# A change to a kernel

A Trainium2 kernel in raw Bass. Each change is traced through the code before it is run; then its result is given, and at the end why.

## The inputs

From the reference program:

~~~python
D_MODEL = 1024
BATCH = 1
SEQ = 512
DEPTH = 2
GRID_W = 64
CTX_LEN = 256
N_Q_HEADS = 8
N_KV_HEADS = 2
GROUP = N_Q_HEADS // N_KV_HEADS
HEAD_DIM = 64
ATTN_WIDTH = N_Q_HEADS * HEAD_DIM
KV_WIDTH = N_KV_HEADS * HEAD_DIM
CONV_WIDTH = D_MODEL - ATTN_WIDTH
IN_WIDTH = ATTN_WIDTH + 2 * KV_WIDTH + 2 * CONV_WIDTH
CONV_KERNEL = 31
CONV_PAD = CONV_KERNEL // 2
WINDOW = 128
BLOCK_Q = 128
SPAN = BLOCK_Q + 2 * WINDOW
D_FF = -(-8 * D_MODEL // (3 * 256)) * 256
ROPE_BASE = 10000.0
ROPE_HALF = HEAD_DIM // 2
ROPE_FREQS = HEAD_DIM // 4
EPS = 1e-6
NEG_INF = -1e30
SCALE = HEAD_DIM ** -0.5
kernel_name = "hybrid_swa_conformer_dit"
_drawn_inputs = setup_inputs
def setup_inputs(seed: int = 0) -> dict:
    key = jax.random.key(seed)
    ks = jax.random.split(key, 20)
    f32 = jnp.float32
    nrm = lambda k, shape, s: jax.random.normal(k, shape, f32) * s
    return {
        "x": nrm(ks[0], (BATCH, SEQ, D_MODEL), 1.0),
        "c": nrm(ks[1], (BATCH, D_MODEL), 1.0),
        "ctx": nrm(ks[2], (BATCH, CTX_LEN, D_MODEL), 1.0),
        "c_ctx": nrm(ks[3], (D_MODEL,), 1.0),
        "w_ada": nrm(ks[4], (DEPTH, D_MODEL, 6 * D_MODEL), D_MODEL ** -0.5),
        "b_ada": nrm(ks[5], (DEPTH, 6 * D_MODEL), 0.02),
        "g_mix": 1.0 + nrm(ks[6], (DEPTH, D_MODEL), 0.05),
        "w_in": nrm(ks[7], (DEPTH, D_MODEL, IN_WIDTH), D_MODEL ** -0.5),
        "attn_sink": nrm(ks[8], (DEPTH, N_Q_HEADS), 1.0),
        "w_dw": nrm(ks[9], (DEPTH, CONV_KERNEL, CONV_WIDTH), CONV_KERNEL ** -0.5),
        "b_dw": nrm(ks[10], (DEPTH, CONV_WIDTH), 0.02),
        "ln_g": 1.0 + nrm(ks[11], (DEPTH, CONV_WIDTH), 0.05),
        "ln_b": nrm(ks[12], (DEPTH, CONV_WIDTH), 0.02),
        "g_attn_out": 1.0 + nrm(ks[13], (DEPTH, ATTN_WIDTH), 0.05),
        "g_conv_out": 1.0 + nrm(ks[14], (DEPTH, CONV_WIDTH), 0.05),
        "w_out": nrm(ks[15], (DEPTH, D_MODEL, D_MODEL), D_MODEL ** -0.5),
        "g_ffn": 1.0 + nrm(ks[16], (DEPTH, D_MODEL), 0.05),
        "w_gate_up": nrm(ks[17], (DEPTH, D_MODEL, 2 * D_FF), D_MODEL ** -0.5),
        "w_down": nrm(ks[18], (DEPTH, D_FF, D_MODEL), D_FF ** -0.5),
        "g_final": 1.0 + nrm(ks[19], (D_MODEL,), 0.05),
    }
def setup_inputs(seed=0):
    import zlib
    import numpy as np
    out = dict(_drawn_inputs(seed))
    spreads = {}
    factors = {'attn_sink': 8.0, 'b_dw': 3.931, 'ln_b': 5.275}
    for name, (base, spread) in spreads.items():
        noise = np.random.default_rng([zlib.crc32(name.encode()), seed]).standard_normal(out[name].shape)
        drawn = base * np.exp(spread * noise) if base else spread * noise
        out[name] = __import__('jax').numpy.asarray(drawn.astype(out[name].dtype))
    for name, factor in factors.items():
        out[name] = (out[name] * factor).astype(out[name].dtype)
    return out
~~~

## The kernel

This version passes the check below. Parts that the changes do not touch are left out, as marked.

~~~python
import math
from contextlib import ExitStack
import numpy as np
import concourse.bass as bass
from concourse import mybir
F32, F32R, BF16 = mybir.dt.float32, mybir.dt.float32r, mybir.dt.bfloat16
ALU, ACT, AX = mybir.AluOpType, mybir.ActivationFunctionType, mybir.AxisListType
P = 128
D = 1024
DT = D // P
DEPTH = 2
N, L = 512, 256
T = N + L
TB, NB, LB = T // P, N // P, L // P
HEADS, KV, HD = 8, 2, 64
GRP = HEADS // KV
AW = HEADS * HD
CW = D - AW
CT = CW // P
TAPS = 31
PAD = TAPS // 2
HC = N + 2
HW = HC + L + 2
# ... lines 24 to 28 left out
SCALE = HD ** -0.5
MASKED = -1e30
MODS = 6
AG = 3
AGW = MODS * D // AG
CC = N + PAD
# ... lines 35 to 51 left out
FIRST, USES = {}, {}
# ... lines 53 to 74 left out
        self.engine, self.sem, self.n = engine, sem, 0
# ... lines 76 to 79 left out
def hybrid_backbone(nc, xT, params, w_ada, w_conv, w_mix, w_out, w_gu, w_dn0, w_dn1, w_dn2,
                    rope, ident_in, masks_in, out):
    with ExitStack() as ctx:
        def sb(name, shape, dt=F32):
            return ctx.enter_context(nc.sbuf_tensor(name, shape, dt))
        def sem(name):
            return ctx.enter_context(nc.semaphore(name))
# ... lines 87 to 96 left out
        ssum = sb("ssum", [P, T])
        sq = [sb(f"sq{j}", [P, T]) for j in range(2)]
        tmp = [sb(f"tmp{j}", [P, T]) for j in range(2)]
        act_out = sb("act_out", [P, T])
        rs = sb("inv_root", [P, T])
        shifted = sb("shift_product", [P, 2, 2])
# ... lines 103 to 107 left out
        mod = sb("mod", [P, DEPTH, MODS * DT, 2])
# ... lines 109 to 112 left out
        ident = sb("ident", [P, P])
        identb = sb("identb", [P, P], BF16)
        maskb = sb("maskb", [P, 2, P], BF16)
        mean_col = sb("mean_col", [P, 2])
        ones = sb("ones", [P, P])
        pick = sb("pick_stream", [P, 2, 32])
        per_tok = sb("per_tok", [P, 2, TB])
        mx = sb("row_max", [P, 4])
        nmax = sb("neg_max", [P, 4])
        nsink = sb("nsink", [P, DEPTH, HEADS])
        esink = sb("esink", [P, 4])
        psums = sb("psums", [P, 4])
        eps = sb("eps", [P, 1])
        sum_mark = sb("sum_mark", [P, 1])
        with ExitStack() as h_scope:
            hH = h_scope.enter_context(nc.sbuf_tensor("h_high", [P, DT, HW], F32R))
            hL = h_scope.enter_context(nc.sbuf_tensor("h_low", [P, DT, HW], F32R))
            with ExitStack() as s:
                z = s.enter_context(nc.sbuf_tensor("z_padded", [P, CT, ZW], F32))
                cv = s.enter_context(nc.sbuf_tensor("conv", [P, CT, T], F32))
                K2 = s.enter_context(nc.sbuf_tensor("k_stacked", [P, KV, 2, T], F32R))
                Q2 = s.enter_context(nc.sbuf_tensor("q_stacked", [P, HEADS, T], F32R))
            with ExitStack() as s:
                conv_high = s.enter_context(nc.sbuf_tensor("conv_high", [P, CT, ZW], F32R))
                conv_low = s.enter_context(nc.sbuf_tensor("conv_low", [P, CT, T], F32R))
                s.enter_context(nc.sbuf_tensor("gap_k_stacked", [P, KV * 2 * T], F32))
                attn_high = s.enter_context(nc.sbuf_tensor("attn_high", [P, CT, T], F32R))
                attn_low = s.enter_context(nc.sbuf_tensor("attn_low", [P, CT, T], F32R))
            with ExitStack() as s:
                s.enter_context(nc.sbuf_tensor("gap_z_conv", [P, CT * (ZW + T)], F32))
                s.enter_context(nc.sbuf_tensor("gap_k", [P, KV * 2 * T + HEADS * T - 2 * SH * RW], F32))
# ... lines 144 to 146 left out
            with ExitStack() as s:
                s.enter_context(nc.sbuf_tensor("gap_conv", [P, CT * (ZW + T)], F32))
                ada_in_u = s.enter_context(nc.sbuf_tensor("ada_in_u", [P, AGW], F32))
            with ExitStack() as s:
                s.enter_context(nc.sbuf_tensor("gap_ff", [P, 2 * max(CHUNKS) * T], F32))
# ... lines 152 to 155 left out
        with ExitStack() as s:
            prob = s.enter_context(nc.sbuf_tensor("prob", [P, 3, 5 * P], F32))
            V = s.enter_context(nc.sbuf_tensor("v_tokens", [P, TB, KV * HD], F32))
            s.enter_context(nc.sbuf_tensor("gap", [P, CT * HW - 5 * P * 3 - TB * KV * HD], F32))
            aT = s.enter_context(nc.sbuf_tensor("attn_out", [P, CT, T], F32))
            s.enter_context(nc.sbuf_tensor("gap2", [P, CT * (HW - T)], F32))
            PT = s.enter_context(nc.sbuf_tensor("probT", [P, 2, 5, GRP, P], F32))
        bank = ctx.enter_context(nc.psum_tensor("banks", [P, 8, 512], F32))
        wide = bank[:].rearrange("p b n -> p (b n)")
        ADA, SMALL, BC, PTB = 4, 5, 6, 4
        probs = [prob[:, 0, :], prob[:, 1, :], prob[:, 2, :], act_out[:, 0:5 * P]]
        def score_place(u, keys):
            at = 1024 * (u % 2) + (P if len(keys) == 5 else 0)
# ... lines 169 to 174 left out
        zr_in = [sem(f"z_shifted_in{j}") for j in range(2)]
        y_out = sem("out_stored")
        w_high, w_low = sem("w_high_ready"), sem("w_low_ready")
        gemm = sem("gemm_tile_done")
        slot_free = [sem(f"slot_read_out{j}") for j in range(2)]
        consts, cond_ok, casts_ok, nsink_ok = sem("constants_set"), sem("cond_ready"), sem("casts_ready"), sem("neg_sink_ready")
        ada_mm, ada_rowed = sem("ada_unit_done"), sem("ada_rows_copied")
        ada_read = sem("ada_tile_added")
        ada_tr, ada_cols = sem("ada_rows_transposed"), sem("ada_columns_ready")
        sum_ok, tok_mm, tok_root = sem("feature_sum_ready"), sem("token_mean_done"), sem("token_root_done")
        diag_ok, bc_ok = sem("diagonal_ready"), sem("stat_broadcast_done")
        sq_ok, sq_used = sem("square_ready"), sem("square_added")
        high_ok, h_ok, rs_ok = sem("h_high_ready"), sem("h_tile_ready"), sem("inv_root_ready")
        sh_high, sh_ok, sh_out = sem("shift_high_ready"), sem("shift_ready"), sem("gated_tile_ready")
# ... lines 189 to 195 stand in the diff
        pt_ps, pt_ok = sem("prob_transposed"), sem("probT_ready")
        pv_ok, a_ok = sem("pv_done"), sem("attn_group_ready")
        ln_d, ln_y, ln_s = sem("conv_centred"), sem("conv_scaled"), sem("conv_silu_done")
        conv_sum, conv_hi, conv_lo = sem("conv_sum_ready"), sem("conv_high_ready"), sem("conv_low_ready")
        an_ok = sem("attn_normalised")
        ff_high, ff_low = sem("ff_high_ready"), sem("ff_low_ready")
        y_ok = sem("out_tile_ready")
        dve_self, pool_self = sem("dve_self"), sem("pool_self")
        def col(name, i, layer=0):
            o = (layer * LAYER_COLS if name not in ("g_final", "cond") else 0) + OFF[name] + i
            return par[:, o:o + 1]
        def streams(context):
            return [(0, N, 0)] + ([(N, T, 1)] if context else [])
        def hcols(a, b):
            return slice(a, b) if a < N else slice(a + HC - N, b + HC - N)
        def mod_cols(context):
            return [(0, 0, N), (1, HC, HW)] if context else [(0, 0, N // 2), (1, N // 2, HC)]
# ... lines 213 to 222 left out
        STATS = [(l, s) for l in range(DEPTH) for s in ("n1", "mean", "var", "cn", "an", "n2")] + [(DEPTH, "n1")]
        sum_index = {s: i for i, s in enumerate([s for s in STATS if s[1] in ("n1", "an", "n2")])}
        conv_sum_index = {s: i for i, s in enumerate([s for s in STATS if s[1] in ("mean", "var", "cn")])}
        stat_index = {s: i for i, s in enumerate(STATS)}
# ... lines 227 to 239 left out
        group_index = {g: i for i, g in enumerate(groups)}
        ADA_IN = {(0, "u"): 1, (0, "qkv"): 2, (0, "gu0"): 3, (0, "gu1"): 4, (0, "dn1"): 5}
# ... lines 242 to 245 left out
        def gates_before(layer, where):
            return layer * (CT + FT) + (CT if where == "gu" else 0)
        def ada_units(layer, name, block):
# ... lines 249 to 256 stand in the diff
                place = k % 2
                uses[place] += 1
                second = {ADA_IN[0, "u"]: ada_in_u[:], ADA_IN[0, "qkv"]: ada_in_qkv}.get(g, ada_in_ff[:])
# ... lines 260 to 317 left out
        def _(pe):
# ... lines 319 to 334 left out
            def ada_turn(g):
                pe.wait_ge(ada_rowed, g + 1)
                for j in range(4):
                    last = nc.tensor.transpose(bank[:, SMALL, P * j:P * j + P], ada_row[g][:, P * j:P * j + P], ident[:])
                last.then_inc(ada_tr, 1)
# ... lines 340 to 344 left out
            def stat_tokens(key, blocks):
                sum_ready(key)
                width = mean_col[:, 0:1] if key[1] in ("n1", "n2") else mean_col[:, 1:2]
                for b in range(blocks):
                    last = mm(bank[:, SMALL, b:b + 1], ssum[:, P * b:P * b + P], width, start=True, stop=True)
                last.then_inc(tok_mm, 1)
            def stat_broadcast(key, blocks):
                if key[1] == "mean":
                    sum_ready(key)
                    pe.wait_ge(conv_ok, (CT - 1) * (key[0] + 1))
                    lat, con = ssum[:, 0:N], ssum[:, N:T]
                else:
                    pe.wait_ge(diag_ok, root_index[key] + 1)
                    if key[1] == "cn":
                        pe.wait_ge(a_ok, group_index[key[0], len(queries(key[0])) - 1] + 1)
                    if key[1] == "an":
                        pe.wait_ge(rs_ok, rs_index[key[0], "cn"] + 1)
                    lat, con = scratch[:, 0:N], scratch[:, N:T]
                last = mm(bank[:, BC, 0:N], ones[:], lat, start=True, stop=True)
                if blocks > NB:
                    last = mm(bank[:, BC + 1, 0:L], ones[:], con, start=True, stop=True)
                last.then_inc(bc_ok, 1)
# ... lines 367 to 380 left out
            def gemm_block(layer, name, i, j, ktiles, rhsH, rhsL, cols, ready=None, after=()):
                pe.wait_ge(w_low, i * 2 + (2 * FIRST[layer, name] + j + 1))
                if not isinstance(i, int) or USES[layer, name] + i > 0:
                    pe.wait_ge(slot_free[j], i + USES[layer, name])
                tile_product(j, 0, j, ktiles, rhsH, rhsL, 0, cols, ready, after)
# ... lines 386 to 446 left out
            def attention(layer, blocks):
                qs = queries(layer)
                order = [(q, i) for q in range(len(qs)) for i in range(GRP)]
                unit0 = GRP * group_index[layer, 0]
                def scores(n):
                    q, i = order[n]
# ... lines 453 to 462 stand in the diff
                    parts, at = [], first
                    for tiles in KEY_TILES[b]:
                        parts += [(at, P * len(tiles), Q2[:, g * GRP + i, P * b:P * b + P],
                                   key_columns(K2[:, g, part, :], tiles)) for part in range(2)]
                        at += P * len(tiles)
                    if b < NB:
                        place, m0, m1 = MASK_AT[b][0], *MASK_AT[b][1:]
                        parts.append((first + P * place, P * (m1 - m0), identb[:],
                                      maskb[:, m0:m1, :].rearrange("p m t -> p (m t)")))
                    in_bank = [at // 512 for at, *_ in parts]
                    for m, (at, w, lhs, rhs) in enumerate(parts):
                        last = mm(wide[:, at:at + w], lhs, rhs, start=in_bank[m] not in in_bank[:m],
                                  stop=in_bank[m] not in in_bank[m + 1:], skip_group_check=True)
                    last.then_inc(s_ok, 1)
                def turn(n):
# ... lines 478 to 486 left out
                    last.then_inc(pt_ps, 1)
                def values(q, m):
                    g, b, keys = qs[q]
                    n = group_index[layer, q]
                    if m == 0:
                        pe.wait_ge(pt_ok, GRP * (n + 1))
                        if q == 0:
                            pe.wait_ge(rs_ok, rs_index[layer, "var"] + 1)
                        if n >= 2:
                            pe.wait_ge(a_ok, n - 1)
                    for odd in range(2):
                        last = mm(bank[HD * odd:HD * odd + HD, BC + n % 2, 0:2 * P], V[:, keys[m], HD * g:HD * g + HD],
                                  PT[:, n % 2, m, 2 * odd:2 * odd + 2, :].rearrange("p h q -> p (h q)"),
# ... lines 500 to 515 stand in the diff
                        scores(n + 4)
                    if n >= GRP:
                        q = n // GRP - 1
                        for m in range(len(qs[q][2])):
# ... lines 520 to 532 left out
            for layer in range(DEPTH):
                context = layer == 0
                blocks = TB if context else NB
                pe.wait_ge(sh_ok, 2 * layer + 1)
                phase(layer, "u", DT, hH, hL, mod_cols(context), (h_ok, h_index[layer, "n1"]),
# ... lines 538 to 545 stand in the diff
                            ada_unit(u)
                        if ("qkv", 2 * i + j) in CONV_AFTER:
# ... lines 548 to 557 stand in the diff
                out_phase(layer, "oa", blocks)
                pe.wait_ge(sh_ok, 2 * layer + 2)
                for c, tiles in enumerate(CHUNKS):
                    phase(layer, f"gu{c}", DT, hH, hL, mod_cols(context), (h_ok, h_index[layer, "n2"]) if c == 0 else None,
# ... lines 562 to 566 left out
        def _(act):
            f = nc.scalar.activation
            def split_high(layer, name, i, j):
                step = 4 if name in ("oa", "ob") else 2
                done = 2 * USES[layer, name] + (2 * j + 2 if step == 4 else j + 1)
                act.wait_ge(gemm, i * step + done)
                act.wait_ge(raw_in[j], i * 16 + 16 * (FIRST[layer, name] + 2))
                k = ktiles_after(layer, name, i)
                f(wH[j][:, 0:k, :], raw[j][:, 0:k, :], ACT.Copy).then_inc(w_high, 1)
# ... lines 576 to 579 left out
            def square(series, layer, k, src):
                n = sq_index[layer, series] + k
                if n >= 2:
                    act.wait_ge(sq_used, n - 1)
                w = src.shape[-1]
                f(sq[n % 2][:, 0:w], src, ACT.Square).then_inc(sq_ok, 1)
            def root(key, blocks):
                act.wait_ge(tok_mm, root_index[key] + 1)
                f(per_tok[:, 0, 0:blocks], bank[:, SMALL, 0:blocks], ACT.Sqrt, bias=eps[:]).then_inc(tok_root, 1)
            def copy_root(key, width):
                act.wait_ge(bc_ok, stat_index[key] + 1)
                f(rs[:, 0:width], wide[:, 512 * BC:512 * BC + width], ACT.Copy).then_inc(rs_ok, 1)
# ... lines 592 to 599 left out
            def ada_rows(g):
# ... lines 601 to 603 left out
                f(ada_row[g], bank[:, ADA, :], ACT.Copy).then_inc(ada_rowed, 1)
            def ada_after(layer, name):
                if (layer, name) in ADA_IN and name in ON_PE:
                    ada_rows(ADA_IN[layer, name])
            def conv_copy(layer, k, width):
# ... lines 609 to 618 stand in the diff
                        f(cv[:, k, 0:width], z[:, k, 0:width], ACT.Silu, bias=col("ln_b", k, layer),
                          scale=col("ln_g", k, layer)).then_inc(ln_s, 1)
                elif n in (8, 9, 10, 11):
# ... lines 622 to 624 left out
                elif n in (12, 13, 14, 15):
                    k = n - 12
                    f(conv_high[:, k, 0:width], cv[:, k, 0:width], ACT.Copy, scale=col("g_conv", k, layer)).then_inc(conv_hi, 1)
            def attention(layer, width):
                qs = queries(layer)
                order = [(q, i) for q in range(len(qs)) for i in range(GRP)]
                unit0 = GRP * group_index[layer, 0]
                def exponential(n):
                    u, (q, i) = unit0 + n, order[n]
                    w, c = P * len(qs[q][2]), u % 4
                    act.wait_ge(max_ok, u + 1)
                    if u >= 4:
                        act.wait_ge(pt_ps, u - 3)
                    f(probs[u % 4][:, 0:w], score_place(u, qs[q][2]), ACT.Exp,
                      bias=nmax[:, c:c + 1], scale=SCALE, accum_out=psums[:, c:c + 1])
                    f(esink[:, c:c + 1], col("sink", qs[q][0] * GRP + i, layer), ACT.Exp,
                      bias=nmax[:, c:c + 1]).then_inc(exp_ok, 1)
                def prob_turned(n):
                    u, (q, i) = unit0 + n, order[n]
                    group = group_index[layer, q]
                    if n >= 2 * GRP:
                        act.wait_ge(pv_ok, group - 1)
                    w = len(qs[q][2])
# ... lines 648 to 660 stand in the diff
            act.wait_ge(consts, 5)
            f(cond[:, :, 0:2], par[:, OFF["cond"]:OFF["cond"] + 2 * DT].rearrange("p (k v) -> p k v", v=2),
              ACT.Silu).then_inc(cond_ok, 1)
# ... lines 664 to 669 left out
            f(maskb[:].rearrange("p m t -> p (m t)"), act_out[:, 0:2 * P], ACT.Copy).then_inc(casts_ok, 1)
# ... lines 671 to 679 left out
            for layer in range(DEPTH):
# ... lines 681 to 685 left out
                for i in range(PAIRS_OF["u"]):
# ... lines 687 to 690 left out
                    act.wait_ge(slot_free[1], USES[layer, "u"] + i + 1)
                    if CT * layer + i:
                        act.wait_ge(z_ok, CT * layer + i)
                    for a, b, v in streams(context):
                        last = f(act_out[:, a:b], tmp[1][:, a:b], ACT.Sigmoid, bias=shifted[:, 1, v:v + 1])
# ... lines 696 to 727 stand in the diff
                act.wait_ge(a_ok, group_index[layer, len(queries(layer)) - 1] + 1)
                for k in range(CT):
                    square("an", layer, k, aT[:, k, 0:width])
                copy_root((layer, "cn"), width)
                for t in range(DT):
# ... lines 733 to 736 left out
                    if t == 5:
                        for k in range(CT):
                            act.wait_ge(an_ok, CT * layer + k + 1)
                            f(attn_high[:, k, 0:width], aT[:, k, 0:width], ACT.Copy).then_inc(high_ok, 1)
# ... lines 741 to 799 left out
        def _(dve):
            chain = Chain(dve, dve_self)
            tt, stt, ts = nc.vector.tensor_tensor, nc.vector.scalar_tensor_tensor, nc.vector.tensor_scalar
            def f32(ap):
                return ap.bitcast(F32)
            def split_low(layer, name, i, j):
                dve.wait_ge(w_high, i * 2 + (2 * FIRST[layer, name] + j + 3))
                k = ktiles_after(layer, name, i)
                tt(wL[j][:, 0:k, :], raw[j][:, 0:k, :], f32(wH[j][:, 0:k, :]), ALU.subtract).then_inc(w_low, 1)
            def add_square(series, layer, k, width):
                n = sq_index[layer, series] + k
                dve.wait_ge(sq_ok, n + 1)
                if k:
                    dve.wait_ge(sq_used, n)
                    tt(ssum[:, 0:width], ssum[:, 0:width], sq[n % 2][:, 0:width], ALU.add).then_inc(sq_used, 1)
                else:
                    nc.vector.tensor_copy(ssum[:, 0:width], sq[n % 2][:, 0:width]).then_inc(sq_used, 1)
            def sum_done(series, layer, tiles):
                dve.wait_ge(sq_used, sq_index[layer, series] + tiles)
                nc.vector.tensor_copy(mx[:, 0:1], ssum[:, 0:1]).then_inc(sum_ok, 1)
            def diagonal(key, blocks):
                n = root_index[key] + 1
                dve.wait_ge(tok_root, n)
                chain.link(nc.vector.reciprocal(per_tok[:, 1, 0:blocks], per_tok[:, 0, 0:blocks]))
                for b in range(blocks):
                    last = ts(diag[:, b, :], ident[:], per_tok[:, 1, b:b + 1], None, ALU.mult)
                last.then_inc(diag_ok, 1)
# ... lines 827 to 838 left out
            def scale_product(slot, context):
                src, like = product(slot, context)
                nc.vector.tensor_copy(shifted[:, slot, :], shift_cols(slot))
                tt(like(tmp[slot]), src, like(rs), ALU.mult).then_inc(slot_free[slot], 1)
            def ada_columns(g):
                layer, gg = g // AG, g % AG
# ... lines 845 to 851 left out
                if gg != 1:
                    which = gg // 2
                    vec = 1 if gg == 0 else 4
                    o = layer * LAYER_COLS + OFF["g_mix" if which == 0 else "g_ffn"]
                    for v in range(2):
                        last = stt(out=gain[:, layer, which, :, v], in0=mod[:, layer, vec * DT:(vec + 1) * DT, v],
                                   scalar=1.0, in1=par[:, o:o + DT], op0=ALU.add, op1=ALU.mult)
                    chain.link(last)
                nc.vector.tensor_copy(mx[:, 1:2], mod[:, layer, 16 * gg, 0:1]).then_inc(ada_cols, 1)
            def ada_after(layer, name):
                if (layer, name) in ADA_IN:
                    ada_columns(ADA_IN[layer, name])
            def ada_multiply(unit):
                g, k = unit
# ... lines 866 to 878 left out
            def update(layer, slot, use, gate, t, context):
                dve.wait_ge(slot_free[slot], use)
# ... lines 881 to 884 left out
                last.then_inc(slot_free[slot], 1)
            def gate_out(layer, name, t, context):
                n = DT * layer + t
                dve.wait_ge(gemm, 2 * USES[layer, name] + t + 1)
                if n >= 2:
                    dve.wait_ge(x_added, n - 1)
                for a, b, v in streams(context):
# ... lines 892 to 901 stand in the diff
                    dve.wait_ge(s_ok, u + 1)
                    nc.vector.reduce_max(mx[:, c:c + 1], score_place(u, qs[q][2]), AX.X).then_inc(row_ok, 1)
                def neg_max(n):
                    u, (q, i) = unit0 + n, order[n]
# ... lines 906 to 909 left out
                def add_sink(n):
                    u, c = unit0 + n, (unit0 + n) % 4
                    dve.wait_ge(exp_ok, u + 1)
                    tt(psums[:, c:c + 1], psums[:, c:c + 1], esink[:, c:c + 1], ALU.add).then_inc(sink_ok, 1)
# ... lines 914 to 922 left out
                def group_out(q):
                    (g, b, _), n = qs[q], group_index[layer, q]
                    dve.wait_ge(pv_ok, n + 1)
                    nc.vector.tensor_copy(aT[:, 2 * g:2 * g + 2, P * b:P * b + P],
# ... lines 927 to 933 stand in the diff
                        row_max(n + 4)
                    if 0 <= n + 2 < len(order):
                        invert(n + 2)
                    if n + 4 < len(order):
# ... lines 938 to 943 stand in the diff
                        stt(out=conv_low[:, k, 0:width], in0=cv[:, k, 0:width], scalar=col("g_conv", k, layer),
                            in1=f32(conv_high[:, k, 0:width]), op0=ALU.mult, op1=ALU.subtract).then_inc(conv_lo, 1)
                    if n % GRP == 0 and n >= 2 * GRP:
# ... lines 947 to 960 stand in the diff
                if context:
                    ts(r[:, N:T], r[:, N:T], shifted[:, j, 1:2], None, ALU.add)
                stt(out=rot[:, 0:N], in0=rot[:, 0:N], scalar=shifted_rot[:, 0:1], in1=sinT[:], op0=ALU.add, op1=ALU.mult)
# ... lines 964 to 969 stand in the diff
                ts(nsink[:, layer, :], par[:, o:o + HEADS], -1.0, None, ALU.mult).then_inc(nsink_ok, 1)
            for k in range(DT):
# ... lines 972 to 976 left out
            for j in range(2):
                dve.wait_ge(w_high, j + 1)
                tt(wL[j][:], raw[j][:], f32(wH[j][:]), ALU.subtract).then_inc(w_low, 1)
# ... lines 980 to 983 left out
            for layer in range(DEPTH):
# ... lines 985 to 989 left out
                def taps(first, last):
                    if first == 0:
                        dve.wait_ge(zpad, layer + 1)
                    for j in range(first, last):
                        for a, b, v in streams(context):
                            at = (CC if v else 0) + j
# ... lines 996 to 1004 left out
                def u_pair(i):
# ... lines 1006 to 1011 left out
                    dve.wait_ge(gemm, 2 * use + 2)
                    scale_product(1, context)
                    split_low(layer, "u", i, 1)
                    dve.wait_ge(slot_free[0], use + 1)
                    dve.wait_ge(gate_ok, i + gates_before(layer, "u") + 1)
                    for a, b, v in streams(context):
                        at = PAD if a == 0 else CC + PAD
                        last = stt(out=z[:, i, at:at + b - a], in0=tmp[0][:, a:b], scalar=shifted[:, 0, v:v + 1],
                                   in1=act_out[:, a:b], op0=ALU.add, op1=ALU.mult)
                    last.then_inc(z_ok, 1)
                    dve.wait_ge(z_ok, CT * layer + i + 1)
                for i in range(PAIRS_OF["u"]):
# ... lines 1024 to 1064 stand in the diff
                    add_square("an", layer, k, width)
                sum_done("an", layer, CT)
                dve.wait_ge(rs_ok, rs_index[layer, "cn"] + 1)
                for t in range(DT):
# ... lines 1069 to 1073 left out
                    if t == 4:
                        dve.wait_ge(bc_ok, stat_index[layer, "an"] + 1)
                        for k in range(CT):
                            stt(out=aT[:, k, 0:width], in0=aT[:, k, 0:width], scalar=col("g_attn", k, layer),
                                in1=wide[:, 512 * BC:512 * BC + width], op0=ALU.mult, op1=ALU.mult).then_inc(an_ok, 1)
# ... lines 1079 to 1253 left out
    blocks = np.stack([np.concatenate([w[:, P * k:P * k + P, o:o + P] for k in ks], axis=2)
                       for o, ks in zip(outs, k_tiles)], axis=1)
# ... lines 1256 to 1265 left out
def host_constants():
# ... lines 1267 to 1274 left out
    rope = np.stack([np.cos(ang), sign * np.sin(ang)]).astype(np.float32)
    q, k = np.arange(P)[:, None], np.arange(P)[None, :]
    masks = np.concatenate([np.where(k >= q, 0.0, MASKED), np.where(k <= q, 0.0, MASKED)], axis=1).astype(np.float32)
    return rope, np.eye(P, dtype=np.float32), masks
def kernel(**inputs):
# ... lines 1280 to 1288 left out
        table.append(a["w_dw"][l][:, 0:P].T)
    table.append(cols(a["g_final"]))
# ... lines 1291 to 1297 stand in the diff
    w_out = np.ascontiguousarray(wo.transpose(0, 3, 1, 2, 4, 5).reshape(DEPTH, 2, 4, P, 2 * CT * P))
    gu = [o for i in range(FT) for o in (P * i, D_FF + P * i)]
# ... lines 1300 to 1305 left out
    rope, ident, masks = host_constants()
# ... lines 1307 to 1319 left out
~~~

## The check

Each version is built for the chip and then run in the instruction-level simulator with its race detector on. The run must end, and the outputs must be finite and agree with the reference within bounds. A version can fail by a data race, a semaphore race, a deadlock, NaN or inf, wrong values, a read of memory that it has not written, or a refusal by the build. The simulator fills memory that was never written with NaN and refuses most reads of bytes that still belong to an earlier tile. The race detector takes semaphore waits and drains, with what follows from them, as order. Queue order serves between TensorE's matmuls and transposes, except in the row-tile case below; on another engine it does not order a compute instruction's write after an earlier compute instruction's read, whatever the distance. It also counts as data races, when nothing orders them, two engines on one PSUM bank and 32-partition quadrant, reads included; two matmuls from different row tiles of one tiling mode into one bank and quadrant; and two Pool instructions in which different Q7 cores both read or both write the same 16 partitions, the cores being counted from each operand's start partition. A wait on an engine's compute instruction covers its earlier compute instructions. Most reads of SBUF or PSUM bytes last written under another tensor's name are refused, padding included.

## Change 1, to the kernel above

~~~diff
--- before.py
+++ after.py
@@ -189,7 +189,8 @@
         x_added, gate_ok, z_ok, ff_ok = sem("x_tile_added"), sem("gate_ready"), sem("z_ready"), sem("ff_product_ready")
         conv_mm, conv_ok, zpad = sem("conv_sums_done"), sem("conv_tile_copied"), sem("z_padding_zero")
         conv0_ok = sem("conv_tile0_ready")
-        r_ok, qk_high, qk_ok = sem("rope_done"), sem("qk_high_ready"), sem("qk_ready")
+        r_ok, qk_high, q_ok = sem("rope_done"), sem("qk_high_ready"), sem("q_ready")
+        k_low, k_ok = sem("k_low_ready"), sem("k_ready")
         v_ok, v_tr, v_ready = sem("v_copied"), sem("v_transposed"), sem("v_ready")
         s_ok, max_ok, exp_ok, prob_ok = sem("scores_done"), sem("max_ready"), sem("exp_ready"), sem("prob_ready")
         row_ok, sink_ok, recip_ok = sem("row_max_ready"), sem("sink_added"), sem("inv_sum_ready")
@@ -249,8 +250,11 @@
             if (layer, name) not in ADA_IN:
                 return []
             blocks = 2 * PAIRS_OF[name]
-            at = (0, 1, 1, 2, 3, 3, 4, 5) if name == "qkv" else [blocks // DT * k for k in range(DT)]
+            at = (0, 1, 1, 2, 2, 3, 3, 4) if name == "qkv" else [blocks // DT * k for k in range(DT)]
             return [(ADA_IN[layer, name], k) for k in range(DT) if at[k] == block]
+        V_TILE, LAST_Q = 4, 5
+        ROPE_INDEX = {0: 0, 1: 1, 2: 2, 3: 3, LAST_Q: 4}
+        TURNED_BY_DVE = (8, 9)
         ADA_PLACES, uses, last_use = {}, [0, 0], [(ada_mm, DT), (ada_mm, DT)]
         for g in range(1, 2 * AG):
             for k in range(DT):
@@ -453,10 +457,13 @@
                     g, b, keys = qs[q]
                     u = unit0 + n
                     if n == 0:
-                        pe.wait_ge(qk_ok, 5 * (layer + 1))
+                        pe.wait_ge(k_ok, layer + 1)
+                        pe.wait_ge(q_ok, CT * layer + 2)
                         pe.wait_ge(conv_ok, (CT - 1) * (layer + 1))
-                        for j in range(2):
-                            pe.wait_ge(slot_free[j], USES[layer, "ob"])
+                    if n < 2:
+                        pe.wait_ge(slot_free[n], USES[layer, "ob"])
+                    if i == 0 and q == len(qs) // 2:
+                        pe.wait_ge(q_ok, CT * (layer + 1))
                     if u >= 2:
                         pe.wait_ge(exp_ok, u - 1)
                     first = 1024 * (u % 2) + (P if len(keys) == 5 else 0)
@@ -500,16 +507,21 @@
                                   start=(m == 0), stop=(m == len(keys) - 1), tile_position=(0, HD * odd))
                     if m == len(keys) - 1:
                         last.then_inc(pv_ok, 1)
-                scores(0)
+                turn_last = layer == 0
+                gemm_block(layer, "qkv", 2, 1, DT, hH, hL, mod_cols(blocks == TB),
+                           after=[(0, lambda: stat_tokens((layer, "var"), blocks)), (4, lambda: scores(0))])
+                if turn_last:
+                    ada_turn(ADA_IN[layer, "qkv"])
+                scores(1)
+                stat_broadcast((layer, "var"), blocks)
+                scores(2)
                 pe.wait_ge(v_ok, layer + 1)
                 pe.wait_ge(ada_cols, AG * (layer + 1))
                 for b in range(TB):
                     last = nc.tensor.transpose(wide[:, 512 * PTB + P * b:512 * PTB + P * b + P],
-                                               tmp[1][:, P * b:P * b + P], ident[:])
+                                               tmp[0][:, P * b:P * b + P], ident[:])
                 last.then_inc(v_tr, 1)
-                for n in range(1, 4):
-                    scores(n)
-                stat_broadcast((layer, "var"), blocks)
+                scores(3)
                 for n in range(len(order)):
                     turn(n)
                     if n + 4 < len(order):
@@ -538,8 +550,10 @@
                       (layer, "n1") if layer else None, TB)
                 for i in range(PAIRS_OF["qkv"]):
                     for j in range(2):
+                        if 2 * i + j == LAST_Q:
+                            break
                         turn = i + j == 0 and (layer, "qkv") in TURN_IN
-                        keys_or_values = 2 * i + j in (0, 5)
+                        keys_or_values = 2 * i + j in (0, V_TILE)
                         gemm_block(layer, "qkv", i, j, DT, hH, hL, mod_cols(context or keys_or_values),
                                    after=[(DT - 1, lambda: ada_turn(TURN_IN[layer, "qkv"]))] if turn else ())
                         for u in ada_units(layer, "qkv", 2 * i + j):
@@ -548,10 +562,6 @@
                             conv_tile(layer, CONV_AFTER["qkv", 2 * i + j])
                         if 2 * i + j == 1:
                             stat_broadcast((layer, "mean"), blocks)
-                        if 2 * i + j == 4:
-                            stat_tokens((layer, "var"), blocks)
-                if (layer, "qkv") in ADA_IN:
-                    ada_turn(ADA_IN[layer, "qkv"])
                 attention(layer, blocks)
                 stat_tokens((layer, "cn"), blocks)
                 out_phase(layer, "ob", blocks)
@@ -609,10 +619,16 @@
                 act.wait_ge(conv_mm, (CT - 1) * layer + k)
                 f(cv[:, k, 0:width], wide[:, 512 * BC:512 * BC + width], ACT.Identity, bias=col("b_dw", k, layer))\
                     .then_inc(conv_ok, 1)
+            def q_high(layer, t, width):
+                head, j = 2 * (ROPE_INDEX[t] - 1), t % 2
+                act.wait_ge(r_ok, 5 * layer + ROPE_INDEX[t] + 1)
+                f(Q2[0:HD, head, 0:width], tmp[j][0:HD, 0:width], ACT.Copy)
+                f(Q2[HD:P, head + 1, 0:width], tmp[j][HD:P, 0:width], ACT.Copy).then_inc(qk_high, 1)
             def conv_norm(layer, n, width):
-                if n == 0:
-                    act.wait_ge(slot_free[1], USES[layer, "ob"])
-                    copy_root((layer, "var"), width)
+                if n in (0, 1):
+                    split_high(layer, "qkv", 2, n)
+                elif n == 5:
+                    q_high(layer, LAST_Q, width)
                 elif n == 7:
                     for k in range(CT):
                         act.wait_ge(ln_y, CT * layer + k + 1)
@@ -648,13 +664,17 @@
                     act.wait_ge(pt_ps, u + 1)
                     f(PT[:, group % 2, 0:w, i % 2 * 2 + i // 2, :],
                       wide[:, 512 * PTB:512 * PTB + P * w].rearrange("p (k q) -> p k q", k=w), ACT.Copy).then_inc(pt_ok, 1)
-                act.wait_ge(v_tr, layer + 1)
-                f(V[:], wide[:, 512 * PTB:512 * PTB + T].rearrange("p (t c) -> p t c", t=TB), ACT.Copy).then_inc(v_ready, 1)
                 for n in range(-3, len(order)):
-                    if n >= 0:
+                    if n >= 0 and n not in TURNED_BY_DVE:
                         prob_turned(n)
                     if n + 3 < len(order):
                         exponential(n + 3)
+                    if n == -2:
+                        act.wait_ge(slot_free[1], USES[layer, "ob"])
+                        copy_root((layer, "var"), width)
+                        act.wait_ge(v_tr, layer + 1)
+                        f(V[:], wide[:, 512 * PTB:512 * PTB + T].rearrange("p (t c) -> p t c", t=TB), ACT.Copy)\
+                            .then_inc(v_ready, 1)
                     if n >= 0:
                         conv_norm(layer, n, width)
             act.wait_ge(par_in, 16)
@@ -696,32 +716,31 @@
                     last.then_inc(gate_ok, 1)
                 ada_after(layer, "u")
                 conv_copy(layer, 2, width)
-                for i in range(3):
-                    for j in range(2):
-                        split_high(layer, "qkv", i, j)
-                        t = 2 * i + j
-                        if 0 < t < 5:
-                            act.wait_ge(r_ok, 5 * layer + t + 1)
-                            f(Q2[0:HD, 2 * t - 2, 0:width], tmp[j][0:HD, 0:width], ACT.Copy)
-                            f(Q2[HD:P, 2 * t - 1, 0:width], tmp[j][HD:P, 0:width], ACT.Copy).then_inc(qk_high, 1)
-                        elif t == 0:
-                            act.wait_ge(r_ok, 5 * layer + t + 1)
-                            for g in range(KV):
-                                for half in range(2):
-                                    last = f(K2[HD * half:HD * half + HD, g, 0, :], tmp[0][HD * g:HD * g + HD, :], ACT.Copy)
-                            last.then_inc(qk_high, 1)
-                            conv_copy(layer, CT - 1, width)
-                        else:
-                            act.wait_ge(slot_free[1], USES[layer, "qkv"] + 3)
-                            for a, b, v in streams(True):
-                                last = f(tmp[1][:, a:b], tmp[1][:, a:b], ACT.Identity, bias=shifted[:, 1, v:v + 1])
-                            last.then_inc(v_ok, 1)
-                        if t == 2:
-                            for k in range(CT):
-                                act.wait_ge(ln_d, CT * layer + k + 1)
-                                square("var", layer, k, z[:, k, 0:width])
-                        if t == 4:
-                            root((layer, "var"), blocks)
+                for t in range(V_TILE):
+                    split_high(layer, "qkv", t // 2, t % 2)
+                    if t == 2:
+                        for k in range(CT):
+                            act.wait_ge(ln_d, CT * layer + k + 1)
+                            square("var", layer, k, z[:, k, 0:width])
+                    if t:
+                        q_high(layer, t, width)
+                    else:
+                        act.wait_ge(r_ok, 5 * layer + 1)
+                        for g in range(KV):
+                            for half in range(2):
+                                last = f(K2[HD * half:HD * half + HD, g, 0, :], tmp[0][HD * g:HD * g + HD, :], ACT.Copy)
+                        last.then_inc(qk_high, 1)
+                        conv_copy(layer, CT - 1, width)
+                        act.wait_ge(k_low, layer + 1)
+                        for g in range(KV):
+                            other = HD * (1 - g)
+                            last = f(K2[other:other + HD, g, 1, :], K2[HD * g:HD * g + HD, g, 1, :].bitcast(F32), ACT.Copy)
+                        last.then_inc(k_ok, 1)
+                act.wait_ge(slot_free[0], USES[layer, "qkv"] + 3)
+                for a, b, v in streams(True):
+                    last = f(tmp[0][:, a:b], tmp[0][:, a:b], ACT.Identity, bias=shifted[:, 0, v:v + 1])
+                last.then_inc(v_ok, 1)
+                root((layer, "var"), blocks)
                 ada_after(layer, "qkv")
                 attention(layer, width)
                 root((layer, "cn"), blocks)
@@ -892,10 +911,18 @@
                     last = stt(out=tmp[t % 2][:, a:b], in0=bank[:, 2 * (t % 2) + (a >= N), 0:b - a],
                                scalar=mod[:, layer, 2 * DT + t, v:v + 1], in1=rs[:, a:b], op0=ALU.mult, op1=ALU.mult)
                 last.then_inc(slot_free[t % 2], 1)
-            def attention(layer, width):
+            def attention(layer, width, context):
                 qs = queries(layer)
                 order = [(q, i) for q in range(len(qs)) for i in range(GRP)]
                 unit0 = GRP * group_index[layer, 0]
+                def prob_turned(n):
+                    u, (q, i) = unit0 + n, order[n]
+                    group, w = group_index[layer, q], len(qs[q][2])
+                    dve.wait_ge(pv_ok, group - 1)
+                    dve.wait_ge(pt_ps, u + 1)
+                    nc.vector.tensor_copy(PT[:, group % 2, 0:w, i % 2 * 2 + i // 2, :],
+                                          wide[:, 512 * PTB:512 * PTB + P * w].rearrange("p (k q) -> p k q", k=w))\
+                        .then_inc(pt_ok, 1)
                 def row_max(n):
                     u, (q, _) = unit0 + n, order[n]
                     c = u % 4
@@ -927,7 +954,11 @@
                                           bank[:, BC + n % 2, 0:2 * P].rearrange("p (h q) -> p h q", h=2)).then_inc(a_ok, 1)
                 row_max(0)
                 neg_max(0)
+                rope_product(layer, LAST_Q, context)
+                ada_after(layer, "qkv")
                 for n in range(-3, len(order)):
+                    if n in TURNED_BY_DVE:
+                        prob_turned(n)
                     if 0 <= n + 2 < len(order):
                         add_sink(n + 2)
                     if n + 4 < len(order):
@@ -938,6 +969,13 @@
                         neg_max(n + 4)
                     if 0 <= n + 2 < len(order):
                         divide(n + 2)
+                    if n in (1, 2):
+                        split_low(layer, "qkv", 2, n - 1)
+                    if n == 3:
+                        dve.wait_ge(bc_ok, stat_index[layer, "var"] + 1)
+                        rope_turn(layer, LAST_Q, context)
+                    if n == 6:
+                        q_low(layer, LAST_Q, width)
                     if n in (16, 17, 18, 19):
                         k = n - 16
                         dve.wait_ge(conv_hi, CT * layer + k + 1)
@@ -947,14 +985,19 @@
                         group_out(n // GRP - 2)
                 group_out(len(qs) - 2)
                 group_out(len(qs) - 1)
-            def rope(layer, t, j, context, split):
+            def rope_product(layer, t, context):
+                dve.wait_ge(gemm, 2 * USES[layer, "qkv"] + t + 1)
+                if t == 2:
+                    dve.wait_ge(k_low, layer + 1)
+                elif t > 2:
+                    dve.wait_ge(q_ok, CT * layer + t - 2)
+                scale_product(t % 2, context)
+            def rope_turn(layer, t, context):
                 turned = [(m + FREQS) % 32 for m in range(32)]
+                j = t % 2
                 r, rot = tmp[j], scratch
-                dve.wait_ge(gemm, 2 * USES[layer, "qkv"] + t + 1)
                 if layer + t:
-                    dve.wait_ge(r_ok, 5 * layer + t)
-                scale_product(j, split)
-                split_low(layer, "qkv", t // 2, j)
+                    dve.wait_ge(r_ok, 5 * layer + ROPE_INDEX[t])
                 dve.wait_ge(slot_free[j], USES[layer, "qkv"] + t // 2 + 1)
                 nc.vector.stream_shuffle(shifted_rot[:], shifted[:, j, :], turned)
                 chain.link(nc.vector.stream_shuffle(rot[:, 0:N], r[:, 0:N], turned))
@@ -964,6 +1007,12 @@
                 chain.link(stt(out=r[:, 0:N], in0=r[:, 0:N], scalar=shifted[:, j, 0:1], in1=cosT[:], op0=ALU.add,
                                op1=ALU.mult))
                 tt(r[:, 0:N], r[:, 0:N], rot[:, 0:N], ALU.add).then_inc(r_ok, 1)
+            def q_low(layer, t, width):
+                head, j = 2 * (ROPE_INDEX[t] - 1), t % 2
+                dve.wait_ge(qk_high, 5 * layer + ROPE_INDEX[t] + 1)
+                tt(Q2[HD:P, head, 0:width], tmp[j][0:HD, 0:width], f32(Q2[0:HD, head, 0:width]), ALU.subtract)
+                tt(Q2[0:HD, head + 1, 0:width], tmp[j][HD:P, 0:width], f32(Q2[HD:P, head + 1, 0:width]),
+                   ALU.subtract).then_inc(q_ok, 1)
             dve.wait_ge(par_in, 16)
             for layer in range(DEPTH):
                 o = layer * LAYER_COLS + OFF["sink"]
@@ -1024,41 +1073,30 @@
                     u_pair(i)
                     if i:
                         taps(10 * i - 5, 10 * i + (i == 3))
-                for i in range(3):
-                    for j in range(2):
-                        t = 2 * i + j
-                        if 0 < t < 5:
-                            rope(layer, t, j, context, context)
-                            dve.wait_ge(qk_high, 5 * layer + t + 1)
-                            tt(Q2[HD:P, 2 * t - 2, 0:width], tmp[j][0:HD, 0:width], f32(Q2[0:HD, 2 * t - 2, 0:width]),
-                               ALU.subtract)
-                            tt(Q2[0:HD, 2 * t - 1, 0:width], tmp[j][HD:P, 0:width], f32(Q2[HD:P, 2 * t - 1, 0:width]),
-                               ALU.subtract).then_inc(qk_ok, 1)
-                        elif t == 0:
-                            rope(layer, t, j, True, True)
-                            dve.wait_ge(qk_high, 5 * layer + t + 1)
-                            for g in range(KV):
-                                for half in range(2):
-                                    last = tt(K2[HD * half:HD * half + HD, g, 1, :], tmp[0][HD * g:HD * g + HD, :],
-                                              f32(K2[HD * g:HD * g + HD, g, 0, :]), ALU.subtract)
-                            last.then_inc(qk_ok, 1)
-                        else:
-                            dve.wait_ge(gemm, 2 * USES[layer, "qkv"] + t + 1)
-                            dve.wait_ge(qk_ok, 5 * layer + 4)
-                            scale_product(1, True)
-                            split_low(layer, "qkv", i, j)
-                        if t == 1:
-                            ada_after(layer, "u")
-                            dve.wait_ge(bc_ok, stat_index[layer, "mean"] + 1)
-                            for k in range(CT):
-                                for a, b, _v in streams(context):
-                                    last = stt(out=z[:, k, a:b], in0=wide[:, 512 * BC + a:512 * BC + b], scalar=-1.0 / CW,
-                                               in1=cv[:, k, a:b], op0=ALU.mult, op1=ALU.add)
-                                last.then_inc(ln_d, 1)
-                        if t == 4:
-                            diagonal((layer, "var"), blocks)
-                ada_after(layer, "qkv")
-                attention(layer, width)
+                for t in range(V_TILE):
+                    rope_product(layer, t, context or t == 0)
+                    split_low(layer, "qkv", t // 2, t % 2)
+                    if t > 1:
+                        q_low(layer, t - 1, width)
+                    rope_turn(layer, t, context or t == 0)
+                    if t == 0:
+                        dve.wait_ge(qk_high, 5 * layer + 1)
+                        for g in range(KV):
+                            own = slice(HD * g, HD * g + HD)
+                            last = tt(K2[own, g, 1, :], tmp[0][own, :], f32(K2[own, g, 0, :]), ALU.subtract)
+                        last.then_inc(k_low, 1)
+                    if t == 1:
+                        ada_after(layer, "u")
+                        dve.wait_ge(bc_ok, stat_index[layer, "mean"] + 1)
+                        for k in range(CT):
+                            for a, b, _v in streams(context):
+                                last = stt(out=z[:, k, a:b], in0=wide[:, 512 * BC + a:512 * BC + b], scalar=-1.0 / CW,
+                                           in1=cv[:, k, a:b], op0=ALU.mult, op1=ALU.add)
+                            last.then_inc(ln_d, 1)
+                rope_product(layer, V_TILE, True)
+                q_low(layer, V_TILE - 1, width)
+                diagonal((layer, "var"), blocks)
+                attention(layer, width, context)
                 diagonal((layer, "cn"), blocks)
                 dve.wait_ge(tok_mm, root_index[layer, "cn"] + 1)
                 for k in range(CT):
@@ -1291,7 +1329,7 @@
     table.append(np.stack([cols(a["c"][0]), cols(a["c_ctx"])], axis=2).reshape(P, 2 * DT))
     tokens = np.concatenate([a["x"][0], a["ctx"][0]], axis=0)
     q_k_v, half = AW + 2 * KV * HD, AW + 2 * KV * HD + CW
-    mix = [o for i in range(CT) for o in (q_k_v + P * i, half + P * i)] + [P * i for i in (CT, *range(CT), CT + 1)]
+    mix = [o for i in range(CT) for o in (q_k_v + P * i, half + P * i)] + [P * i for i in (CT, 0, 1, 2, CT + 1, 3)]
     w_mix = weight_blocks(a["w_in"], mix, [range(DT)] * len(mix))
     wo = a["w_out"].reshape(DEPTH, 2, CT, P, DT // 2, 2, P)
     wo = wo.transpose(0, 1, 4, 3, 5, 2, 6).reshape(DEPTH, 2, 2, 2, P, 2 * CT * P)
~~~

### Trace

1. Hunks in order.
- `qk_ok` becomes `q_ok`; `k_low` and `k_ok` are new.
- Ada units go to blocks (0,1,1,2,2,3,3,4). V becomes tile 4 (slot 0), the last Q tile becomes 5 (slot 1). `ROPE_INDEX` and `TURNED_BY_DVE` are new.
- PE: `scores` waits change. Block 5 moves into attention with `stat_tokens` and `scores(0)` inside it; V is transposed from `tmp[0]`.
- ACT: `q_high`; `split_high(2, j)` moves to n = 0, 1; `copy_root` and the V copy move to n = -2; K's low half is duplicated by ACT.
- DVE: `prob_turned` for 8 and 9, `rope_product`/`rope_turn`/`q_low`, and `ada_after` inside attention.
- Host: the column order of `mix`.

2. Tile order. `mix` gives column blocks 4, 0, 1, 2, 5, 3, which are K, Q0, Q1, Q2, V, Q3. `head = 2 * (ROPE_INDEX[t] - 1)` gives 0, 2, 4 for t = 1..3 and 6 for t = 5. Correct.

3. Ada units. The last unit is at block 4, and the PE loop breaks only at 5, so all eight run. `ada_turn` follows block 5. ACT's `ada_after` comes after `root`, so its row copy, and with it `ada_rowed`, does not depend on block 5 finishing.

4. K. DVE writes `K2[own, g, 1, :]` after `qk_high` 5·layer+1, then increments `k_low`. ACT waits `k_low` and copies to `other = HD * (1 - g)`, partitions 64-127 for g=0 and 0-63 for g=1. Both halves of part 1 are written before `k_ok`. The copied values are already float32r, so nothing more is lost.

5. Does a slot's `tmp` get overwritten early? t=2 waits `k_low` (tmp[0] read by both engines). t=3 waits `q_ok` 4·layer+1, raised by `q_low(1)` during t=2. t=4 waits +2, raised by `q_low(2)` during t=3. t=5 waits +3, raised by `q_low(3)` before attention. Each `q_low` waited for `qk_high`, so ACT's reads are covered too. V's bias waits `slot_free[0]` at USES+3, the third product in slot 0. Closed.

6. Weights. Block 5 needs the split done at t=3, by `split_high(1,1)` and `split_low(1,1)`. The splits for `ob` come at ACT n=0, 1 and DVE n=1, 2. ACT waits `gemm` for blocks 4 and 5 before overwriting `wH`, and DVE inherits that through `w_high`.

7. Block 5 and `scores(0)`. Block 5 uses banks 2, 3; `scores(0)` uses bank 0 after `slot_free[0]`, raised by V's product. That product needs only gemm 4, `k_ok` needs only tile 0, and `q_ok` 4·layer+2 needs only tile 3. No cycle.

8. Does the first exponential overwrite h during block 5? `prob` starts at the bytes of `h_high`. `exponential(0)` writes `prob[:, 0, :]`, at most 640 of tile 0's 772 columns. It follows `s_ok` through `row_max(0)`, and `s_ok` follows the matmuls issued up to the hook at k = 4; the Trainium skill says matmuls complete in order. With k as the outer loop, the remaining reads are tiles 5..7. The body of `tile_product` is left out. `exponential(1)` needs `scores(1)`, issued after the block.

9. Bank 5. `stat_tokens(var)` writes it, `root` reads it, then `ada_turn` overwrites it in layer 0 after `ada_rowed`, incremented by ACT after `root`. In layer 1 the next writer is the V transpose. Is `v_ok` too early for that, being raised before `root`? Yes, but PE has by then waited `diag_ok` in `stat_broadcast`, which follows `tok_root`. Closed.

10. `rs`. `copy_root(var)` at n=-2 overwrites `inv_root`, which tile 5's product still reads. `act.wait_ge(slot_free[1], USES[layer, "ob"])` stands before it, and three products in slot 1 give that count.

11. Start order. PE: `scores(1)` needs tile 5's product; broadcast; `scores(2)` needs exp 0; V transposes; `scores(3)` needs exp 1. ACT: exp 0, exp 1, root copy, V copy. Exp 1 precedes the wait on `v_tr`. DVE issues tile 5's product and the ada columns before `row_max(1)`. Each wait has a producer that does not wait on it.

12. `scratch` holds the var diagonal and is also `rot`. `rope_turn(LAST_Q)` at n=3 follows the wait on `bc_ok` for var. The diagonal's own write follows `q_low(3)`, which waited for `qk_high` after `r_ok`, so the earlier rotation's reads are done. The `cn` diagonal comes after `q_low` at n=6, which waited the same way.

13. Last Q tile. DVE turns it at n=3, ACT copies it at n=5, DVE subtracts at n=6. If queries run head group by head group, PE needs it for unit 24 in layer 0 (issued at n=20) and unit 16 in layer 1 (n=12). `queries` is left out, but the wait at `len(qs) // 2` fits that order.

14. `prob_turned` on DVE for 8 and 9. It waits `pv_ok` base+1 and `pt_ps` u+1, as ACT's version does. Reads of PSUM banks 4, 5 into fp32 SBUF are legal. PE's turn 8 needs `divide(8)`, issued at DVE n=6, and exp 9 from ACT n=6 for the preceding scores. Turn 9 needs `divide(9)` from n=7 and exp 10 from ACT n=7. No deadlock. `pt_ok` now has two incrementing engines; with one transposition place, turn n must follow the copy of n-1, which orders the increments. The lines of `turn` are left out.

15. `mx`. `ada_columns` ends with a write to `mx[:, 1:2]`, and it now runs after `row_max(0)` and `neg_max(0)`. Those use column 0. `row_max(1)` then rewrites column 1. Formerly PE waited `ada_cols` before `scores(1)`, so `s_ok` ordered that rewrite; now `scores(1)` goes ahead of that wait, and only the DVE queue orders the two writes. Is that a race? The value is right on a strict FIFO engine, and no read lies between: `neg_max(1)` follows `row_ok`. The check names a write after an earlier read as unordered by the queue; it does not name write after write. This stays a residual risk, in layer 0 only.

16. Weighing. The riskiest new access is `exponential(0)` writing over `h_high` while block 5 runs; the hook at k = 4, the 640-column extent and `s_ok` close it if k is outermost. The second is the pair of DVE writes to `mx[:, 1:2]`, without a wait but with no reader between. The waits traced for `tmp`, `rs`, `scratch`, banks 4-5 and the weights all close. The forecast is a pass, with a data race as the main alternative.

Verdict before the run: it passes the check (chance of passing: 66 in 100).

### Result

The version failed with a data race.

~~~text
RaceCondition: Single-core race (core 0)
WRITE(row_max) without proper synchronization with prior op WRITE(row_max) which is DVE instruction #210, but this WRITE is only synchronized with DVE instructions through #209.
Prior Instruction I-8664 : DVE TensorCopy wait:S[dve_self]>=45 out=[dt.float32@row_max_set+1:[[4, 128], [1, 1]]] in=[dt.float32@mod_set+64:[[192, 128], [1, 1]]]  update:S[ada_columns_ready]++1
Current Instruction I-8666 : DVE TensorReduce wait:S[scores_done]>=2 out=[dt.float32@row_max_set+1:[[4, 128], [1, 1]]] in=[dt.float32@banks_set+1024:[[4096, 128], [1, 512]]] op=AluOpType.max axis=AxisListType.X  update:S[row_max_ready]++1
~~~

## Trying a fix

Step 15 of the trace already found this fault. I-8664, DVE instruction #210, is the marker write of `ada_columns` to `row_max` column 1; I-8666 is `row_max(1)`, whose `scores_done` >= 2 covers DVE only through #209. The repair tried here supplies completion of #210, signalled by `ada_cols`.

~~~diff
--- before.py
+++ after.py
@@ -957,4 +957,5 @@
                 rope_product(layer, LAST_Q, context)
                 ada_after(layer, "qkv")
+                dve.wait_ge(ada_cols, AG * (layer + 1))
                 for n in range(-3, len(order)):
                     if n in TURNED_BY_DVE:
~~~

The marker write itself raises `ada_cols` to 3 in layer 0, so the new wait orders it before `row_max(1)`. PE already waits for the same count per layer, and the increment needs only `ada_turn`, issued before `scores(1)`, so no cycle arises. In layer 1 the count 6 was reached earlier. The remaining risk is a second fault in the moved work, such as `prob_turned` on DVE or `exponential(0)` over h, which this stop hid. Chance of passing: 72 in 100.

The patched version passed the check.

The pass confirms that waiting on the mark's own `ada_cols` increment cures the fault; the patched version was not run on a chip. The text before the patch credits `scores_done` >= 2 with the order through #209. The printed code gives that wait less: before `scores(1)`, PE waits only as far into the DVE work as `slot_free[1]`, which tile 5's product raises ahead of the ada columns. The order through #209 fits the `dve_self` >= 45 wait printed on I-8664, which follows `chain.link(last)`; the body of `Chain` is left out. Moving PE's wait back before `scores(1)` would undo part of the change. The forecast's "needs only `ada_turn`" is too narrow: `ada_turn` waits `ada_rowed` too, and the counts 3 and 6 rest on left-out calls.

## Why change 1 failed

The check takes waits and drains as order and lets the queue serve between TensorE's matmuls and transposes, except in the row-tile case, but not on DVE. PE's `ada_cols` wait ahead of `scores(1)` used to carry the order back through `s_ok`. For a chip, the Trainium skill's TensorE page calls the Vector queue strict FIFO, and its Vector page says the DRAIN is no visibility fence, measured for reads after writes; harm from two writes is unclear.

The trace in hindsight. Step 15 reached the exact pair and even the lost protection: "Formerly PE waited `ada_cols` before `scores(1)`". It then excused the pair because the check "does not name write after write". The check's general sentence already decided it; the phrase about a write after a read is an emphasis, not a list of every case. That no read lies between is irrelevant to a detector of unordered accesses.

Step 16 repeated the error by ranking the pair below `exponential(0)`, though the missing wait was certain on every schedule. Step 11 had listed the order (ada columns before `row_max(1)`) and checked it for deadlock only. The printed `.then_inc(ada_cols, 1)` on the copy showed the gap: the one printed wait on it was PE's, which now stands after `scores(2)`. The patched version gives DVE a wait on that same count.

To carry over. When a change moves a wait on another engine past the instruction whose semaphore used to carry it back, list the same-engine pairs that it ordered, including two VectorE writes to one scratch column where nobody reads the first value; the queue does not order them for this checker.
